# A change to a kernel

A Trainium2 kernel in raw Bass. Each change is traced through the code before it is run; then its result is given, and at the end why.

## The inputs

From the reference program:

~~~python
D_MODEL = 1024
BATCH = 1
SEQ = 512
DEPTH = 2
DEC_BATCH = 1
DEC_SEQ = 32
PAST_LEN = 256
CHUNK = 64
D_MIX = D_MODEL
D_POOL = D_MIX // 4
POOL_WINDOWS = (2, 4, 8, 16)
POOL_GROUP = D_POOL // len(POOL_WINDOWS)
POOL_HIST = max(POOL_WINDOWS) - 1
D_CONF = (D_MIX - D_POOL) // 2
CONF_WIDTH = 31
D_SC = D_MIX - D_POOL - D_CONF
SC_WIDTH = 3
D_IN = D_POOL + 2 * D_CONF + 3 * D_SC
PEER_HEADS = 8
PEER_NKEYS = 128
PEER_EXPERTS = PEER_NKEYS * PEER_NKEYS
PEER_TOPK = 16
PEER_DKEY = 128
PEER_DHALF = PEER_DKEY // 2
PEER_BLOCK = 128
EPS = 1e-6
kernel_name = 'hybrid_pool_conformer_shortconv_peer_step'
_drawn_inputs = setup_inputs
def setup_inputs(seed: int = 0) -> dict:
    key = jax.random.key(seed)
    ks = jax.random.split(key, 24)
    def nrm(k, shape, scale):
        return jax.random.normal(k, shape, jnp.float32) * scale
    return {
        'x_prompt': nrm(ks[0], (BATCH, SEQ, D_MODEL), 1.0),
        'x_sample': nrm(ks[1], (DEC_BATCH, DEC_SEQ, D_MODEL), 1.0),
        'state_pool': nrm(ks[2], (DEPTH, DEC_BATCH, POOL_HIST, D_POOL), 1.0),
        'state_dwconv': nrm(ks[3], (DEPTH, DEC_BATCH, CONF_WIDTH - 1, D_CONF), 0.5),
        'state_shortconv': nrm(ks[4], (DEPTH, DEC_BATCH, SC_WIDTH - 1, D_SC), 1.0),
        'g_mix': 1.0 + nrm(ks[5], (DEPTH, D_MODEL), 0.02),
        'w_in': nrm(ks[6], (DEPTH, D_MODEL, D_IN), D_MODEL ** -0.5),
        'w_pool': nrm(ks[7], (DEPTH, len(POOL_WINDOWS), POOL_GROUP, POOL_GROUP), POOL_GROUP ** -0.5),
        'pool_scale': 1.0 + nrm(ks[8], (DEPTH, D_POOL), 0.02),
        'w_dw': nrm(ks[9], (DEPTH, CONF_WIDTH, D_CONF), CONF_WIDTH ** -0.5),
        'b_dw': nrm(ks[10], (DEPTH, D_CONF), 0.02),
        'ln_g': 1.0 + nrm(ks[11], (DEPTH, D_CONF), 0.02),
        'ln_b': nrm(ks[12], (DEPTH, D_CONF), 0.02),
        'w_sc': nrm(ks[13], (DEPTH, SC_WIDTH, D_SC), SC_WIDTH ** -0.5),
        'w_out': nrm(ks[14], (DEPTH, D_MIX, D_MODEL), D_MIX ** -0.5),
        'g_ffn': 1.0 + nrm(ks[15], (DEPTH, D_MODEL), 0.02),
        'w_q': nrm(ks[16], (DEPTH, D_MODEL, PEER_HEADS * PEER_DKEY), D_MODEL ** -0.5),
        'sub_keys': nrm(ks[17], (DEPTH, PEER_HEADS, 2, PEER_NKEYS, PEER_DHALF), PEER_DHALF ** -0.5),
        'expert_u': nrm(ks[18], (DEPTH, PEER_EXPERTS, D_MODEL), D_MODEL ** -0.5),
        'expert_v': nrm(ks[19], (DEPTH, PEER_EXPERTS, D_MODEL), PEER_HEADS ** -0.5),
        'g_final': 1.0 + nrm(ks[20], (D_MODEL,), 0.02),
    }
def setup_inputs(seed=0):
    import zlib
    import numpy as np
    out = dict(_drawn_inputs(seed))
    spreads = {}
    factors = {'ln_b': 2.804, 'g_final': 2.953}
    for name, (base, spread) in spreads.items():
        noise = np.random.default_rng([zlib.crc32(name.encode()), seed]).standard_normal(out[name].shape)
        drawn = base * np.exp(spread * noise) if base else spread * noise
        out[name] = __import__('jax').numpy.asarray(drawn.astype(out[name].dtype))
    for name, factor in factors.items():
        out[name] = (out[name] * factor).astype(out[name].dtype)
    return out
~~~

## The kernel

This version passes the check below. Parts that the changes do not touch are left out, as marked.

~~~python
import math
from contextlib import ExitStack
import concourse.bass as bass
from concourse import mybir
ALU = mybir.AluOpType
ACT = mybir.ActivationFunctionType
AX = mybir.AxisListType
F32 = mybir.dt.float32
U32 = mybir.dt.uint32
I32 = mybir.dt.int32
P = 128
RING = 13
GROUP = 8
TICKS = 42
EPS = 1e-6
LOWEST = -3.0e38
NORM, NORM_ROWS, TURN_X, HT_SET, PROJ_A, PROJ_B, GATE_SIGMOID, HISTORY, GLU = 0, 1, 2, 3, 4, 6, 6, 6, 7
CONV, PROJ_C, KEEP_B, POOLING, TURN_B, POOL_MIX, SH_COPY, POOL_KEEP, SHORT, MEAN, CENTRE = 8, 8, 9, 9, 10, 10, 11, 11, 12, 12, 13
OUT_A, OUT_B, SQUARE, VAR, SCALE, SILU, REPEAT, OUT_C, STATES, X1 = 13, 14, 14, 15, 16, 17, 18, 18, 19, 19
# ... lines 20 to 25 stand in the diff
U_QUARTERS = ([8] * 4 + [16] * 2 + [6, 6, 1, 1, 1, 1, 8, 8] + [2] * 8 + [3, 3, 4, 3, 3],
              [4] * 8 + [2, 2, 2, 2, 8, 8, 4, 4] + [4, 6, 6, 8, 8] + [5, 5, 5, 6, 6, 5])
V_CLOSE = [2, 3, 3, 4, 4, 4] + [4] * 6 + [2] * 3
V_QUARTERS = ([0] * 5 + [32, 0, 2, 5, 5, 5, 5, 1, 1, 0, 2, 2, 1, 1, 1, 1, 2, 2, 2, 3, 3, 2] + V_CLOSE,
              [0] * 9 + [6, 6, 6, 2, 2, 2, 2, 0, 2, 1, 2, 1, 2, 2, 2, 3, 3, 2] + V_CLOSE)
# ... lines 31 to 37 stand in the diff
V_CONV = [1] * 8 + [6] * 4 + [0] * 13 + V_LATE
V_SHORT = [0.5] * 8 + [6] * 4 + [0] * 13 + V_LATE
V_LIGHT = [1] * 8 + [4] * 4 + [0.5] * 13 + V_LATE
V_OWN = {0: V_QUARTERS[0], 1: V_QUARTERS[1], 2: V_CONV, 3: V_LIGHT, 4: V_ALONE, 5: V_SHORT, 6: V_LIGHT, 7: V_ALONE, 8: V_SHORT}
U_END = [27, 27, 26, 26, 8, 26, 26, 8, 26, 26]
GELU, WEIGH, TURN = 0, 1, 2
V_PLAN = {0: [(0, 42, 0, 0, 128)], 1: [(0, 42, 1, 0, 96)],
          2: [(0, 25, 1, 96, 128), (29, 42, 2, 0, 56)],
          3: [(0, 25, 2, 56, 84), (25, 35, 2, 84, 128)], 4: [(0, 36, 3, 0, 128), (37, 42, 4, 0, 14)],
          5: [(1, 14, 4, 14, 32), (29, 42, 5, 0, 56)],
          6: [(0, 25, 5, 56, 84), (25, 35, 5, 84, 128)], 7: [(0, 36, 6, 0, 128), (37, 42, 7, 0, 14)],
          8: [(1, 14, 7, 14, 32), (29, 42, 8, 0, 56)], 9: [(0, 25, 8, 56, 128), (29, 42, 9, 0, 48)],
# ... lines 50 to 57 left out
def build(nc, A, O):
    DEPTH, D = A["g_mix"].shape
    SEQ, LS = A["x_prompt"].shape[1], A["x_sample"].shape[1]
    DP, DC, DSC = A["state_pool"].shape[3], A["state_dwconv"].shape[3], A["state_shortconv"].shape[3]
    HP, HC, HS = A["state_pool"].shape[2], A["state_dwconv"].shape[2], A["state_shortconv"].shape[2]
    NE = A["expert_u"].shape[1]
    HEADS, NK, DH = A["sub_keys"].shape[1], A["sub_keys"].shape[3], A["sub_keys"].shape[4]
    TOPK = 16
    KPICK = HEADS * TOPK
    DC8 = D // P
    CP, CC, CS = DP // P, DC // P, DSC // P
# ... lines 69 to 75 left out
    assert (CP, CC, CS, DC8, KPICK, NK, DH, COPIES, SPICK) == (2, 3, 3, 8, 128, 128, 64, 4, 32)
    assert sorted(ORDER) == [(l, k) for l in range(DEPTH) for k in range(TILES)]
    def layer(m):
        return ORDER[m][0]
# ... lines 80 to 83 left out
    def width(m):
        return LS if is_sample(m) else P
# ... lines 86 to 97 left out
    def upto(m, part=QUARTERS - 1):
        return QUARTERS + m if m else part + 1
    def weighed(m, part=QUARTERS - 1):
# ... lines 101 to 109 left out
    def above(m):
        return ORDER.index((layer(m) - 1, ORDER[m][1]))
# ... lines 112 to 118 left out
    def u_at(n, tick):
        if 0 <= n < QUARTERED:
            return [("u", n, r) for r in range(sum(U_QUARTERS[n][:tick]), sum(U_QUARTERS[n][:tick + 1]))]
        return [("u", n, r) for r in share(U_LONG if U_END[n] > 8 else U_WEIGHT, 0, U_END[n], 0, picks(n), tick)] if 0 <= n < ITEMS else []
# ... lines 123 to 125 left out
    def merged(some, others):
        both = [((i + 0.5) / len(part), p, key) for p, part in enumerate((some, others)) for i, key in enumerate(part)]
        return [key for _, _, key in sorted(both)]
    def opening():
        first, second = ([key for tick in ticks for key in u_at(0, tick)] for ticks in (range(4), range(4, 6)))
        some = [key for tick in range(6) for key in v_at(0, tick)]
        return first[:-PARKED - 1] + merged(first[-PARKED - 1:], some[:PARKED]) + merged(second, some[PARKED:])
    FETCHES = opening() + [key for n in range(ITEMS + 1) for tick in range(0 if n else 6, TICKS)
                           for key in v_at(n, tick) + u_at(n, tick)]
    AT = {key: i for i, key in enumerate(FETCHES)}
    assert len(AT) == sum(picks(v) + width(v) for v in range(ITEMS))
# ... lines 137 to 142 left out
    def last_v(v):
        return "v", v, width(v) - 1
# ... lines 145 to 149 left out
    def per_band(v):
        return width(v) // 4
    def bands(v):
        return 4 if is_sample(v) else 1
    def spread(v):
        return P if is_sample(v) else width(v)
    GROUPS = [(v, g) for v in range(ITEMS) for g in range(width(v) // GROUP)]
    def groups_at(n, tick):
        after = v_at(n, tick + 1) if tick + 1 < TICKS else v_at(n + 1, 0)
# ... lines 159 to 162 left out
    def weighed_at(n, tick):
        return [p for p in range(QUARTERS) if n < QUARTERED and tick == GELU_AT[n][p]]
    def loads_at(n, tick):
        return [(i, v) for i, (_, v, at, _) in enumerate(X_PLAN) if at == (n, tick)]
    def sums_at(n, tick):
        return [(i, v) for i, (what, v, _, at) in enumerate(X_PLAN) if at == (n, tick) and what != "norm"]
    def norms_at(n, tick):
        return [(i, v) for i, (what, v, _, at) in enumerate(X_PLAN) if at == (n, tick) and what != "sum"]
# ... lines 171 to 176 left out
    def banded(v, turned):
        size = width(v) // bands(v)
# ... lines 179 to 194 left out
    with ExitStack() as ctx:
# ... lines 196 to 199 left out
        def sem(name):
            return ctx.enter_context(nc.semaphore(name))
# ... lines 202 to 211 left out
        work = sb("work", [P, 1440])
        zbuf = sb("zbuf", [P, CC, HC + P])
# ... lines 214 to 223 left out
        best = sb("best", [P, KPICK])
        ident = sb("ident", [P, P])
# ... lines 226 to 229 left out
        chan = sb("chan", [P, DEPTH, CC, HC + 1 + 3 + HS + 1])
# ... lines 231 to 238 left out
        NCH = HC + 1 + 3 + HS + 1
        TAP, BIAS, LNG, LNB, STAP = 0, HC + 1, HC + 2, HC + 3, HC + 4
        TAP_LOADS = ((0, 16), (16, 24), (24, 28), (28, HC + 1))
        FIRST_TAPS = HC + 1 - 8
        PARTS = ((0, 3), (3, 5), (5, 7), (7, 8))
        upper = work[:, 0:1024]
        zc = work[:, 0:384].rearrange("p (c t) -> p c t", c=CC)
        sig = work[:, 384:768].rearrange("p (c t) -> p c t", c=CC)
        lnstd = work[:, 384:512]
        win_a = work[:, 384:384 + CP * (HP + P)].rearrange("p (c t) -> p c t", c=CP)
        win_b = work[:, 672:672 + CP * (HP + P)].rearrange("p (c t) -> p c t", c=CP)
        pdif = work[:, 960:1216].rearrange("p (c t) -> p c t", c=CP)
        shc = yT[:, CP + CC:DC8, :]
        qT = work[:, 0:1024].rearrange("p (h t) -> p h t", t=P)
        prod = rows[:, 5:9, :].rearrange("p r d -> p (r d)")[:, 0:(HC + 1) * P].rearrange("p (k t) -> p k t", t=P)
        prod01 = rows[:, 9:11, :].rearrange("p r d -> p (r d)").rearrange("p (k c t) -> p k c t", c=2, t=P)
        qT0 = rows[:, RING - 1, :].rearrange("p (h t) -> p h t", t=P)
        cand = work[:, 0:512].rearrange("p (h a b) -> p h a b", h=2, a=TOPK)
        left = work[:, 512:1024]
        onehot = [work[:, o:o + 512].rearrange("p (h s m) -> p h s m", h=2, s=TOPK) for o in (0, 512)]
        tv = work[:, 1024:1088].rearrange("p (h q k) -> p h q k", h=2, q=2)
        ti = work[:, 1088:1152].bitcast(U32).rearrange("p (h q k) -> p h q k", h=2, q=2)
        tif = work[:, 1152:1216].rearrange("p (h q k) -> p h q k", h=2, q=2)
        bj = work[:, 1216:1248].bitcast(U32).rearrange("p (h k) -> p h k", h=2)
        ab = work[:, 1248:1312].bitcast(U32).rearrange("p (q h k) -> p q h k", q=2, h=2)
        abf = work[:, 1312:1376].rearrange("p (q h k) -> p q h k", q=2, h=2)
        ij = work[:, 1376:1440].rearrange("p (q h k) -> p q h k", q=2, h=2)
# ... lines 266 to 275 left out
        p_conv = tri(psB[:, 0:384])
        p_mean, p_var = psB[:, 0:128], psB[:, 128:256]
        p_ya = tri(psB[:, 512:768])
        q0 = [tri(ps[:, o:o + 256]) for ps in (psB, psH) for o in (0, 512)]
        def scores0(pair, h, half, kept=False):
            o = 512 * half + 256 * (pair == 3) + NK * h
            return (psA, acc, x_out if kept else psB, x_out if kept else psB)[pair][:, o:o + NK]
        ids_turned = [psA[:, 0:LS], acc[:, 0:LS], psA[:, 0:LS], psA[:, 512:512 + LS]]
        between, last_place = psB[:, 768:768 + LS], psH[:, 0:LS]
        coef_turned = [[acc[:, 512:512 + LS], psA[:, 0:LS], between, last_place], [between] * 3 + [last_place]]
        p_u0 = tri(psH[:, 0:256])
        FIRST_STD = 14
        first_scale = stat[:, FIRST_STD + 1:FIRST_STD + 2]
# ... lines 289 to 294 stand in the diff
                       [(mbuf, c, HS) for c in range(CS)]
        s_const = sem("consts_made")
        s_ones = sem("vector_consts_made")
        s_prm = sem("taps_loaded")
        s_gn = sem("gains_loaded")
        s_gnT = sem("gains_turned")
        s_gnS = sem("gains_stored")
        s_u0 = sem("first_u_made")
        s_pAt = sem("u_val_gate_by_token_made")
        s_pAc = sem("u_val_gate_by_token_copied")
        s_p2 = sem("first_tap_products_made")
        s_pp = sem("first_tap_products_halved")
# ... lines 307 to 327 left out
        s_qry = sem("queries_made")
        s_sc2 = sem("last_scores_made")
        s_sck = sem("first_tile_last_scores_kept")
        s_hst = sem("states_loaded")
        s_hstT = sem("states_turned")
        s_hist = sem("histories_set")
        s_x = sem("x_loaded")
        s_std1 = sem("x_std")
        s_inv1 = sem("x_std_inverted")
        s_xn = sem("x_normed")
        s_t1 = sem("x_turned")
        s_hT = sem("hT_set")
# ... lines 340 to 345 stand in the diff
        s_var = sem("ln_sum_sq")
        s_lstd = sem("ln_std")
        s_xhat = sem("ln_normed")
        s_pd = sem("pool_diff")
        s_ya = sem("pool_mixed")
        s_sh = sem("s_h_copied")
        s_yp = sem("yT_pool_set")
        s_yb = sem("yT_conf_set")
        s_yc = sem("yT_short_set")
        s_yr = sem("yT_conf_repeated")
        s_nst = sem("new_states_turned")
        s_nsc = sem("new_states_copied")
# ... lines 358 to 395 left out
        def rows_of(m):
            k = ORDER[m][1]
            return slice(k * P, k * P + width(m))
        def x_source(m):
            if layer(m):
# ... lines 401 to 409 left out
        def _(sp):
            def load_params():
# ... lines 412 to 419 left out
                for name, r in (("b_dw", BIAS), ("ln_g", LNG), ("ln_b", LNB)):
# ... lines 421 to 440 left out
            def load_x(m):
# ... lines 442 to 446 left out
                if layer(m):
                    sp.wait_ge(s_xost, stored(above(m)))
                for q in range(loads(m)):
                    n = width(m)
                    sp.dma_start(xb[q * n:(q + 1) * n, :], x_source(m)).then_inc(s_x, 16)
            def load_states(m):
                l = layer(m)
                sp.wait_ge(s_idsT, upto(m - 1))
                sp.dma_start(upper[0:HP, 0:DP], A["state_pool"][l, 0]).then_inc(s_hst, 16)
                sp.dma_start(upper[0:HC, DP:DP + DC], A["state_dwconv"][l, 0]).then_inc(s_hst, 16)
                sp.dma_start(upper[0:HS, DP + DC:D], A["state_shortconv"][l, 0]).then_inc(s_hst, 16)
            def store_states(m):
                l, o = layer(m), "sample" if is_sample(m) else "prompt"
                sp.wait_ge(s_nsc, state_count(m))
                sp.dma_start(O["new_pool_" + o][l, 0], upper[0:HP, 0:DP]).then_inc(s_nso, 16)
                sp.dma_start(O["new_dwconv_" + o][l, 0], upper[0:HC, DP:DP + DC]).then_inc(s_nso, 16)
                sp.dma_start(O["new_shortconv_" + o][l, 0], upper[0:HS, DP + DC:D]).then_inc(s_nso, 16)
            def mixer(m, tick):
# ... lines 465 to 468 left out
                if tick == X1:
                    sp.wait_ge(s_x1, m + 1)
                    sp.dma_start(x_mid[rows_of(m), :], xb[0:width(m), :]).then_inc(s_xst, 16)
# ... lines 472 to 478 left out
            def edges(n, tick):
# ... lines 480 to 499 left out
                if n == SWITCH:
                    before = sum(layer(m) == 0 for m in range(ITEMS))
# ... lines 502 to 538 left out
        def _(pool):
# ... lines 540 to 548 left out
            def first_conv():
# ... lines 550 to 552 left out
                add_halves(prod[:, 16:HC + 1, :], HC + 1 - 16)
                nc.gpsimd.tensor_tensor(zc[:, CC - 1, :], prod[:, 0, :], prod[:, 16, :], ALU.add).then_inc(s_c2, 1)
                pool.wait_ge(s_p2, 3)
                add_halves(prod01, HC + 1 - FIRST_TAPS)
                pool.sem_inc(s_c1, 1)
            nc.gpsimd.memset(w_pool[:, :, :], 0.0).then_inc(s_wpz, 1)
            nc.gpsimd.memset(ident[:, :], 0.0).then_inc(s_const, 1)
            nc.gpsimd.iota(iota_i[:, :], pattern=[[1, TOPK]], base=0, channel_multiplier=0).then_inc(s_const, 1)
            pool.wait_ge(s_const, 2)
            nc.gpsimd.affine_select(out=ident[:, :], in_=ident[:, :], compare_op=ALU.not_equal, fill=1.0,
                                    base=0, pattern=[[-1, P]], channel_multiplier=1).then_inc(s_const, 1)
            first_conv()
            for at, (kind, m, i) in enumerate(FETCHES):
                j = at % RING
# ... lines 567 to 577 left out
                if at == RING - 1:
                    pool.wait_ge(s_sc2, 1)
                if at >= RING:
                    pool.wait_ge(s_free[j], at // RING)
# ... lines 582 to 585 left out
        def _(act):
# ... lines 587 to 592 left out
            def rms_std(src, junk, out, n, done):
                step(nc.scalar.activation(junk, src, ACT.Square, accum_out=stat[0:n, out:out + 1]))
                settle()
                nc.scalar.activation(stat[0:n, out + 1:out + 2], stat[0:n, out:out + 1], ACT.Sqrt,
                                     bias=eps[0:n, :], scale=1.0 / D).then_inc(done, 1)
            def norm_rows(m, col, inverted, done):
                act.wait_ge(inverted, m + 1)
                if m and col == 0:
                    act.wait_ge(s_h, m)
                nc.scalar.activation(xn, xb[:, :], ACT.Copy, scale=stat[:, col + 1:col + 2]).then_inc(done, 1)
            def keep_keys():
                act.wait_ge(s_ktT, 1)
                nc.scalar.copy(keys[:, :, :].rearrange("p h n -> p (h n)"), acc[:, :]).then_inc(s_kset, 1)
# ... lines 606 to 611 stand in the diff
                if tick == NORM:
                    act.wait_ge(s_x, x_loads(m))
                    if m:
                        act.wait_ge(s_idsT, upto(m - 1, 0))
                    rms_std(xb[:, :], psA[:, :], 0, P, s_std1)
                if tick == NORM_ROWS:
                    norm_rows(m, 0, s_inv1, s_xn)
                if tick == PROJ_A + 1 and m:
                    act.wait_ge(s_pAt, m)
                    if m == 1:
                        act.wait_ge(s_ids, routed(0, QUARTERS - 1))
                    nc.scalar.copy(upper, psB[:, :]).then_inc(s_pAc, 1)
# ... lines 624 to 629 stand in the diff
                if tick == (SH_COPY if m else KEEP_B):
                    if m:
                        act.wait_ge(s_pB, m)
                    else:
                        act.wait_ge(s_pC, 1)
                    nc.scalar.copy(shc[:, :, 0:L], p_sh[:, :, 0:L]).then_inc(s_sh, 1)
                if tick == POOL_KEEP:
                    act.wait_ge(s_ya, m + 1)
                    for c in range(CP):
                        step(nc.scalar.activation(yT[:, c, 0:L], p_ya[:, c, 0:L], ACT.Copy,
# ... lines 640 to 645 stand in the diff
                if tick == VAR:
                    act.wait_ge(s_var, m + 1)
                    nc.scalar.activation(lnstd[:, 0:L], p_var[:, 0:L], ACT.Sqrt, bias=eps[:, :],
                                         scale=1.0 / DC).then_inc(s_lstd, 1)
                if tick == SILU:
                    act.wait_ge(s_xhat, m + 1)
                    for c in range(CC):
                        step(nc.scalar.activation(yT[:, CP + c, 0:L], zc[:, c, 0:L], ACT.Silu,
                                                  bias=chan[:, l, c, LNB:LNB + 1], scale=chan[:, l, c, LNG:LNG + 1]))
                    settle()
                    act.sem_inc(s_yb, 1)
                if tick == STD2:
# ... lines 658 to 660 left out
                    else:
                        rms_std(xb[:, :], work[:, 0:D], FIRST_STD, P, s_std2)
# ... lines 663 to 667 left out
                if tick == SCORES:
# ... lines 669 to 672 left out
                    for q in range(2):
                        cols = slice(512 * q, 512 * q + 512)
                        nc.scalar.copy(xb[:, cols], psB[:, cols]).then_inc(s_qt, 1)
                    for q in range(2):
                        act.wait_ge(s_qtT, turned(m, q))
                        nc.scalar.copy(qT[:, 4 * q:4 * q + 4, :], tri(psA[:, 512 * q:512 * q + 512]))\
# ... lines 679 to 681 left out
            def exponents(m, part):
                act.wait_ge(s_e, upto(m, part))
                logit = best[:, columns(m, part, 1)]
                if m:
                    nc.scalar.activation(logit, logit, ACT.Exp).then_inc(s_exp, 1)
                else:
                    act.wait_ge(s_inv2, 1)
                    nc.scalar.activation(logit, logit, ACT.Exp, scale=first_scale).then_inc(s_exp, 1)
            def gelu_of(n, part=0):
# ... lines 691 to 694 left out
                else:
                    nc.scalar.activation(dots[:, cols], dots[:, cols], ACT.Gelu, scale=first_scale).then_inc(s_gelu, 1)
            def keep_coefficients(n):
                act.wait_ge(s_cturn, weighed(n))
                nc.scalar.copy(coefT[:, n % 2, 0:width(n)], psH[:, 0:width(n)]).then_inc(s_cT, 1)
            def keep_quarter(n, part):
                act.wait_ge(s_cturn, weighed(n, part))
                nc.scalar.copy(coefT[:, n, LS * part:LS * (part + 1)], coef_turned[n][part]).then_inc(s_cT, 1)
            def keep_scores():
                act.wait_ge(s_sc2, 1)
                act.wait_ge(s_k1st, 16)
                nc.scalar.copy(x_out[:, :], psB[:, :]).then_inc(s_sck, 1)
            def lay_out_quarter(v, g):
# ... lines 708 to 713 left out
                for q in range(COPIES):
# ... lines 715 to 717 left out
                    step(nc.scalar.copy(dst, src[:, 2 * g4:2 * g4 + 2, :]))
                settle()
                act.sem_inc(s_strip, 1)
            def lay_out(v, g):
# ... lines 722 to 726 left out
                if v == QUARTERED and g < 2:
                    for q in range(1, COPIES):
                        step(nc.scalar.copy(laid_off(q)[:, k % 2 * GROUP:(k % 2 + 1) * GROUP], strip[:, 0:GROUP]))
                    settle()
                dst, src = laid[:, k % 2 * GROUP:(k % 2 + 1) * GROUP], coefT[:, v % 2, 0:width(v)]
                dst = dst.rearrange("p (b a) -> p b a", a=4)
                src = src.rearrange("p (a b) -> p b a", a=4)[:, g * GROUP // 4:(g + 1) * GROUP // 4, :]
                nc.scalar.copy(dst, src).then_inc(s_strip, 1)
            def final_std(i, v):
# ... lines 736 to 740 left out
                rms_std(x_out[0:n, :], work[0:n, 0:D], final_column(v), n, s_fstd)
            def root_table():
                nc.scalar.activation(junk[:, :], eps[:, :], ACT.Sqrt)
            def first_products():
                act.wait_ge(s_z, 1)
                act.wait_ge(s_prmS, 1)
                step(nc.scalar.activation(prod[:, 0, :], zbuf[:, CC - 1, 0:P], ACT.Identity,
                                          bias=chan[:, 0, CC - 1, BIAS:BIAS + 1], scale=chan[:, 0, CC - 1, 0:1]))
                for k in range(1, HC + 1):
# ... lines 750 to 752 left out
                    step(nc.scalar.activation(prod[:, k, :], zbuf[:, CC - 1, k:k + P], ACT.Copy,
                                              scale=chan[:, 0, CC - 1, k:k + 1]))
                settle()
                act.sem_inc(s_p2, 1)
                for k in range(FIRST_TAPS, HC + 1):
                    for c in range(CC - 1):
                        step(nc.scalar.activation(prod01[:, k - FIRST_TAPS, c, :], zbuf[:, c, k:k + P], ACT.Copy,
                                                  scale=chan[:, 0, c, k:k + 1]))
                settle()
                act.sem_inc(s_p2, 1)
            def first_queries():
                for pair in range(HEADS // 2):
                    act.wait_ge(s_qry, pair + 1)
                    nc.scalar.copy(qT0[:, 2 * pair:2 * pair + 2, :], q0[pair])\
                        .then_inc(s_qT, 1)
            act.dma_start(xb[:, :], x_source(0)).then_inc(s_x, 16)
            for j, (k, e) in enumerate(PARTS):
# ... lines 770 to 780 left out
                    keep_keys()
                if tick == NORM2:
                    keep_second_keys()
            first_queries()
            keep_scores()
            exponents(0, 0)
            for n in range(ITEMS + 2):
                for tick in range(TICKS):
                    if (n, tick) == (0, 3):
                        exponents(0, 1)
                    if (n, tick) == (0, 5):
                        exponents(0, 2)
# ... lines 793 to 799 stand in the diff
                        keep_coefficients(v)
                    for i, v in norms_at(n, tick):
# ... lines 802 to 807 stand in the diff
                        else:
                            lay_out(v, g)
        @block.tensor
        def _(pe):
            def turn(out, in_, n=P):
                return nc.tensor.transpose(out, in_, ident[0:n, 0:n])
            def turn_tile(m, out, in_):
                if not is_sample(m):
                    return turn(out[:, 0:P], in_[:, :])
                for q in range(COPIES):
                    r = slice(q * LS, (q + 1) * LS)
                    last = nc.tensor.matmul(out[r, 0:LS], in_[r, 0:SPICK], ident[r, r], start=True, stop=True)
                return last
            def turn_quarter(out, in_, part):
                for q in range(COPIES):
                    last = nc.tensor.matmul(out[q * LS:(q + 1) * LS, :], in_[:, SPICK * part:SPICK * (part + 1)],
                                            ident[:, :].rearrange("p (j q) -> p q j", q=COPIES)[:, q, :],
# ... lines 825 to 841 left out
            def taps():
                pe.wait_ge(s_prm, 16 * (len(TAP_LOADS) + 4))
                for l in range(DEPTH):
                    for c in range(CC):
                        o = (l * CC + c) * 64
# ... lines 847 to 856 left out
            def project_out(m, c, start, stop):
                pe.wait_ge(s_wout, 16 * (layer(m) + 1))
# ... lines 859 to 865 left out
            def project(m, dst, first, k):
                pe.wait_ge(s_win[k // 2], 16 * (layer(m) + 1))
                for c in range(DC8):
                    o = first + c * P
                    last = nc.tensor.matmul(dst[:, c * P:c * P + width(m)], w_in[:, k, o:o + P], hT[:, k, 0:width(m)],
                                            start=k == 0 and c % 4 == 0, stop=k == DC8 - 1, skip_group_check=True)
                return last
            def mixer(m, tick):
                l = layer(m)
                L = width(m)
                if tick == NORM:
                    if is_sample(m):
                        pe.wait_ge(s_hst, 48 * samples(m))
                        for i, (_, _, n) in enumerate(STATE_CHUNKS):
# ... lines 880 to 892 left out
                if tick in (PROJ_A, PROJ_A + 1):
                    for k in range(4 * (tick - PROJ_A), 4 * (tick - PROJ_A) + 4):
                        pe.wait_ge(s_win[k // 2], 16 * (l + 1))
                        for half in (0, 512):
                            last = nc.tensor.matmul(psB[:, half:half + 512], hT[:, k, :], w_in[:, k, half:half + 512],
                                                    start=k == 0, stop=k == DC8 - 1, skip_group_check=True)
# ... lines 899 to 908 left out
                    pe.wait_ge(s_idsT, QUARTERS)
                    pe.wait_ge(s_cT, weighed(0, 1))
                if m and tick in (PROJ_B, PROJ_B + 1):
                    for k in range(4 * (tick - PROJ_B), 4 * (tick - PROJ_B) + 4):
                        for half in (0, 512):
                            nc.tensor.matmul(psA[:, half:half + 512], hT[:, k, :], w_in[:, k, D + half:D + half + 512],
                                             start=k == 0, stop=k == DC8 - 1, skip_group_check=True)
                        if k < DC8 - 1:
                            yield
                if tick == PROJ_C:
                    pe.wait_ge(s_z, m + 1)
                    for k in range(DC8):
# ... lines 921 to 926 stand in the diff
                        last = turn(psA[:, c * P:(c + 1) * P], hT[:, c, :])
                    last.then_inc(s_pB, 1)
                    yield
                if tick == POOL_MIX:
                    if m == 2:
                        pe.wait_ge(s_cT, weighed(1, 0))
                    pe.wait_ge(s_wp, 16 * (l + 1) * len(WINDOWS))
                    pe.wait_ge(s_pd, m + 1)
                    for c in range(CP):
                        last = nc.tensor.matmul(p_ya[:, c, 0:L], w_pool[:, c, :], pdif[:, c, 0:L],
                                                start=True, stop=True)
                    last.then_inc(s_ya, 1)
# ... lines 939 to 944 stand in the diff
                    last.then_inc(s_mean, 1)
                if tick == OUT_A:
                    pe.wait_ge(s_yc, m + 1)
                    project_out(m, 0, True, False)
                    yield
                    project_out(m, 1, False, False)
                if tick == OUT_B:
                    project_out(m, 5, False, False)
                    yield
                    project_out(m, 6, False, False)
                if tick == VAR:
                    pe.wait_ge(s_sq, m + 1)
                    for c in range(CC):
                        last = nc.tensor.matmul(p_var[:, 0:L], ones[:, :], sig[:, c, 0:L],
                                                start=c == 0, stop=c == CC - 1)
# ... lines 960 to 962 left out
                if tick == OUT_C:
                    if outputs_state(m):
                        pe.wait_ge(s_lstd, m + 1)
                        for i, (buf, c, n) in enumerate(STATE_CHUNKS):
                            last = turn(psB[0:n, i * P:(i + 1) * P], buf[:, c, L:L + n])
# ... lines 968 to 994 left out
                if tick in (QUERY, QUERY + 1):
# ... lines 996 to 998 left out
                    for k in range(4 * (tick - QUERY), 4 * (tick - QUERY) + 4):
                        for half in (0, 512):
                            last = nc.tensor.matmul(psB[:, half:half + 512], hT[:, k, :], w_q[:, k, half:half + 512],
                                                    start=k == 0, stop=k == DC8 - 1, skip_group_check=True)
# ... lines 1003 to 1006 left out
                if tick == SCORES:
# ... lines 1008 to 1017 left out
                    for q, dst, made in ((0, psB, s_sc), (1, psA, s_sc2)):
                        yield
                        pe.wait_ge(s_qT, copied(m, q))
                        for h in range(4 * q, 4 * q + 4):
                            for half in range(2):
                                r = slice(half * DH, (half + 1) * DH)
                                to, t, o = dst, slice(0, P), 512 * half + NK * (h % 4)
                                if is_sample(m):
                                    to, t, o = psB, slice(h // 2 * LS, (h // 2 + 1) * LS), 512 * half + NK * (h % 2)
                                last = nc.tensor.matmul(to[t, o:o + NK], qT[r, h, t], keys[r, h, :],
# ... lines 1028 to 1047 left out
            def add_tokens(some):
                for _, v, i in some:
                    at = AT["v", v, i]
# ... lines 1051 to 1059 left out
                    first = (k % 2 * GROUP + i % GROUP + 1) * LS - 1 - (QUARTERS * b if v < QUARTERED else b)
                    start, stop = i < 4, i + 4 >= width(v)
                    parts, n = max(2, sections(v)), sections(v)
                    for s in range(parts):
                        g, c, e = (a + 4 // n * s) % 4, D // parts * s, D // parts * (s + 1)
                        last = nc.tensor.matmul(acc[LS * g:LS * (g + 1), c:e], strip[:, first:first + LS],
                                                rows[:, at % RING, c:e], start=start, stop=stop,
                                                skip_group_check=True)
                    last.then_inc(s_free[at % RING], 1)
            def first_projection():
                pe.wait_ge(s_hT, 1)
                def gated(part):
                    pe.wait_ge(s_win[part], 16)
                    for k in range(*PARTS[part]):
                        for c in range(CP, DC8):
                            last = nc.tensor.matmul(psB[:, c * P:(c + 1) * P], w_in[:, k, c * P:(c + 1) * P], hT[:, k, :],
                                                    start=k == 0 and c in (CP, 4), stop=k == DC8 - 1,
                                                    skip_group_check=True)
                    return last
                def pooled(part):
                    for k in range(*PARTS[part]):
                        for c in range(CP):
                            last = nc.tensor.matmul(p_u0[:, c, :], w_in[:, k, c * P:(c + 1) * P], hT[:, k, :],
                                                    start=k == 0 and c == 0, stop=k == DC8 - 1, skip_group_check=True)
# ... lines 1084 to 1097 left out
            def first_queries():
                pe.wait_ge(s_hT2a, 1)
                pe.wait_ge(s_wq, 16)
                def queries(pair):
                    for k in range(DC8):
                        if k == 4 and pair == 0:
                            pe.wait_ge(s_hT2, 1)
                        for h in (2 * pair, 2 * pair + 1):
                            last = nc.tensor.matmul(q0[pair][:, h % 2, :], w_q[:, k, h * P:(h + 1) * P], hT[:, k, :],
                                                    start=k == 0 and h % 2 == 0, stop=k == DC8 - 1,
                                                    skip_group_check=True)
# ... lines 1109 to 1154 left out
            for n in range(ITEMS + 1):
                for tick in range(TICKS):
# ... lines 1157 to 1161 left out
                    if (n, tick) == (0, GELU_AT[0][0] + 1):
                        turn_quarter_coefficients(0, 0)
                    for part in weighed_at(n, tick):
                        if part and not (n, tick) == (0, GELU_AT[0][0]):
# ... lines 1166 to 1171 left out
                    some = 8 if (n, tick) == (0, 5) else 4
                    if n + 1 < ITEMS:
                        for _ in mixer(n + 1, tick):
                            if tokens:
                                add_tokens(tokens[:some])
                                tokens = tokens[some:]
                    for i in range(0, len(tokens), some):
                        add_tokens(tokens[i:i + some])
                    if (n, tick) == (1, GELU_AT[1][0]):
                        turn_quarter_coefficients(1, 0)
        @block.vector
        def _(dve):
# ... lines 1184 to 1193 left out
            def consts():
# ... lines 1195 to 1201 left out
                for g, w in enumerate(WINDOWS):
# ... lines 1203 to 1213 left out
                dve.wait_ge(s_gnS, 1)
            def channels():
                dve.wait_ge(s_prmT, 1)
                nc.vector.tensor_copy(
                    chan[:, :, :, :].rearrange("p l c r -> p (l c) r"),
                    acc[:, 0:DEPTH * CC * 64].rearrange("p (g r) -> p g r", r=64)[:, :, 0:NCH]).then_inc(s_prmS, 1)
                dve.wait_ge(s_prmS, 1)
            def invert_std(col, n=P):
                return nc.vector.reciprocal(stat[0:n, col + 1:col + 2], stat[0:n, col + 1:col + 2])
            def scale_turned(ps_src, l, first, c=0, e=DC8):
                return nc.vector.tensor_tensor(
                    hT[:, c:e, :], ps_src[:, c * P:e * P].rearrange("p (c t) -> p c t", t=P),
# ... lines 1226 to 1236 stand in the diff
                        if k == 0:
                            step(nc.vector.tensor_scalar(p_conv[:, c, 0:L], z, w, chan[:, l, c, BIAS:BIAS + 1],
                                                         ALU.mult, ALU.add))
                        else:
                            to = zc if k == HC else p_conv
                            step(nc.vector.scalar_tensor_tensor(out=to[:, c, 0:L], in0=z, scalar=w,
                                                                in1=p_conv[:, c, 0:L], op0=ALU.mult, op1=ALU.add))
            def histories(m):
                for buf, h in ((zbuf, HC), (ubuf, HP), (mbuf, HS)):
                    if first_tile(m):
                        chain(nc.vector.memset(buf[:, :, 0:h], 0.0))
# ... lines 1248 to 1250 left out
            def pool_windows(m):
                L = width(m)
                E = HP + L
# ... lines 1254 to 1260 left out
                for g, w in enumerate(WINDOWS):
                    r, c = slice(64 * (g % 2), 64 * (g % 2) + 64), g // 2
                    step(nc.vector.scalar_tensor_tensor(
                        out=pdif[r, c, 0:L], in0=sums[g][r, c, HP:E], scalar=1.0 / w,
# ... lines 1265 to 1275 left out
            def repeat(first, end):
                step(nc.vector.tensor_copy(
                    yT[:, first:end, LS:P].rearrange("p c (q t) -> p c q t", t=LS),
                    yT[:, first:end, 0:LS].unsqueeze(2).to_broadcast([P, end - first, COPIES - 1, LS])))
            def short_conv(m):
                l, L = layer(m), width(m)
# ... lines 1282 to 1284 left out
                step(nc.vector.tensor_tensor(mbuf[:, 0:2, HS:HS + L], p_sc01[:, :, 0:L], shc[:, 0:2, 0:L], ALU.mult))
                dve.wait_ge(s_yp, m + 1)
                step(nc.vector.tensor_tensor(mbuf[:, 2:3, HS:HS + L], p_sc2[:, :, 0:L], shc[:, 2:3, 0:L], ALU.mult))
                settle()
                yield
                for k in range(HS + 1):
                    for c in range(CS):
                        x, w = mbuf[:, c, k:k + L], chan[:, l, c, STAP + k:STAP + k + 1]
                        settle(CS - 1 if k else 0)
                        if k == 0:
                            step(nc.vector.tensor_scalar(sums[:, c, 0:L], x, w, None, ALU.mult))
                        else:
                            step(nc.vector.scalar_tensor_tensor(out=(shc if k == HS else sums)[:, c, 0:L], in0=x, scalar=w,
                                                                in1=sums[:, c, 0:L], op0=ALU.mult, op1=ALU.add))
                settle()
                chain(nc.vector.tensor_tensor(yT[:, CP + CC:DC8, 0:L], p_sb[:, :, 0:L], shc[:, :, 0:L], ALU.mult))
                if is_sample(m):
                    dve.wait_ge(s_yp, m + 1)
                    repeat(0, CP)
                    repeat(CP + CC, DC8)
                    settle()
                dve.sem_inc(s_yc, 1)
            def top16(some):
                back = len(some) - 1
                n = 512 // len(some)
                rest = [left[:, i * n:i * n + values.shape[-1]] for i, (values, _, _) in enumerate(some)]
                for values, out_v, _ in some:
                    step(nc.vector.max(out_v[:, 0:8], values))
                for values, out_v, out_i in some:
# ... lines 1314 to 1316 left out
                for (values, out_v, _), r in zip(some, rest):
                    step(nc.vector.match_replace(r, out_v[:, 0:8], values, LOWEST))
                yield
                for (_, out_v, _), r in zip(some, rest):
                    settle(back)
                    step(nc.vector.max(out_v[:, 8:16], r))
                for (_, out_v, out_i), r in zip(some, rest):
# ... lines 1324 to 1326 left out
            def top_keys(m, pair):
                q = pair // 2
                src = psA if q else psB
                some = [(h, half) for h in range(2) for half in range(2)]
# ... lines 1331 to 1337 left out
                yield from top16([(src[:, o:o + NK] if m else scores0(pair, h, half, True), tv[:, h, half, :], ti[:, h, half, :])
                                  for h, half in some for o in (512 * half + NK * (2 * (pair % 2) + h),)])
                chain(nc.vector.tensor_copy(tif[:, :, :, :], ti[:, :, :, :]))
            def top_sums(m, pair):
# ... lines 1342 to 1346 left out
                yield from top16([(cand[:, h, :, :].rearrange("p a b -> p (a b)"),
                        best[:, (2 * pair + h) * TOPK:(2 * pair + h + 1) * TOPK], bj[:, h, :])
                       for h in range(2)])
            def experts(m, pair):
# ... lines 1351 to 1376 left out
                chain(nc.vector.tensor_scalar(ids[:, o:o + SPICK], idf[m][:, o:o + SPICK],
                                              float(layer(m) * NE), None, ALU.add))
                dve.sem_inc(s_ids, 1)
            def logits(m, part=0):
                cols = columns(m, part, 1)
                heads = (cols.stop - cols.start) // TOPK
                b3 = best[:, cols].rearrange("p (h k) -> p h k", k=TOPK)
# ... lines 1384 to 1387 left out
            def turned_ids(m):
# ... lines 1389 to 1391 left out
                chain(nc.vector.tensor_scalar(idsT[:, m % 2, 0:width(m)], psA[:, 0:width(m)], float(layer(m) * NE),
                                              None, ALU.add))
                dve.sem_inc(s_idsT, 1)
            def turned_quarter(part):
                dve.wait_ge(s_iT, upto(0, part))
                chain(nc.vector.tensor_scalar(idsT[:, 0, LS * part:LS * (part + 1)], ids_turned[part],
                                              float(layer(0) * NE), None, ALU.add))
                dve.sem_inc(s_idsT, 1)
            def softmax(m, part=0):
                cols = columns(m, part, 1)
                heads = (cols.stop - cols.start) // TOPK
                b3 = best[:, cols].rearrange("p (h k) -> p h k", k=TOPK)
# ... lines 1404 to 1442 left out
            def mixer(m, tick):
                l, L = layer(m), width(m)
# ... lines 1445 to 1447 left out
                if tick == HT_SET:
                    if is_sample(m):
# ... lines 1450 to 1452 left out
                        step(nc.vector.tensor_copy(zbuf[:, :, 0:HC], ph[:, CP:CP + CC, 0:HC]))
                        step(nc.vector.tensor_copy(mbuf[:, :, 0:HS], ph[:, CP + CC:DC8, 0:HS]))
# ... lines 1455 to 1459 left out
                if tick == HISTORY:
# ... lines 1461 to 1465 left out
                    step(nc.vector.tensor_copy(ubuf[:, :, HP:HP + L], (p_u if m else p_u0)[:, :, 0:L]))
                    if m == 0:
                        settle()
                if tick == GLU:
                    dve.wait_ge(s_sig, m + 1)
                    chain(nc.vector.tensor_tensor(zbuf[:, :, HC:HC + L], p_val[:, :, 0:L], sig[:, :, 0:L], ALU.mult))
                    dve.sem_inc(s_z, 1)
# ... lines 1473 to 1475 left out
                if CONV <= tick < CONV + CONV_TICKS:
                    yield from taps(m, (taps_of if m else first_taps_of)(tick))
                    if tick == CONV + CONV_TICKS - 1:
                        settle()
                        if m == 0:
                            dve.wait_ge(s_c1, 1)
                            chain(nc.vector.tensor_tensor(zc[:, 0:CC - 1, :], p_conv[:, 0:CC - 1, :], prod01[:, 0, :, :],
# ... lines 1483 to 1487 left out
                if tick == CENTRE:
                    dve.wait_ge(s_mean, m + 1)
                    nc.vector.scalar_tensor_tensor(
                        out=zc[:, :, 0:L], in0=p_mean[:, 0:L].unsqueeze(1).to_broadcast([P, CC, L]),
                        scalar=-1.0 / DC, in1=zc[:, :, 0:L], op0=ALU.mult, op1=ALU.add).then_inc(s_d, 1)
                if tick == SCALE:
                    dve.wait_ge(s_lstd, m + 1)
                    chain(nc.vector.reciprocal(lnstd[:, 0:L], lnstd[:, 0:L]))
                    nc.vector.tensor_tensor(zc[:, :, 0:L], zc[:, :, 0:L],
                                            lnstd[:, 0:L].unsqueeze(1).to_broadcast([P, CC, L]), ALU.mult)\
                        .then_inc(s_xhat, 1)
                if tick == REPEAT and is_sample(m):
                    dve.wait_ge(s_yb, m + 1)
                    repeat(CP, CP + CC)
                    settle()
                    dve.sem_inc(s_yr, 1)
                if tick == STATES and outputs_state(m):
                    dve.wait_ge(s_nst, state_count(m))
                    dve.wait_ge(s_yb, m + 1)
                    for n, cols in ((HP, slice(0, DP)), (HC, slice(DP, DP + DC)), (HS, slice(DP + DC, D))):
# ... lines 1508 to 1580 left out
            for tick in (CONV, CONV + 1, CONV + 2, SHORT, CONV + 3):
# ... lines 1582 to 1639 left out
~~~

## The check

Each version is built for the chip and then run in the instruction-level simulator with its race detector on. The run must end, and the outputs must be finite and agree with the reference within bounds. A version can fail by a data race, a semaphore race, a deadlock, NaN or inf, wrong values, a read of memory that it has not written, or a refusal by the build. The simulator fills memory that was never written with NaN and refuses most reads of bytes that still belong to an earlier tile.

## Change 1, to the kernel above

~~~diff
--- before.py
+++ after.py
@@ -20,6 +20,8 @@
 STD2, NORM2, TURN_X1, HT2_SET, QUERY, SCORES, ROUTE, FINISH, LOAD_X = 20, 21, 22, 23, 24, 26, 27, 39, 28
 TURN_H = 40
 CONV_TICKS = 4
+SHARED = 3
+PIECE = 4
 QUARTERS = 4
 QUARTERED = 2
 GELU_AT = ((4, 6, 14, 27), (8, 16, 21, 27))
@@ -31,7 +33,7 @@
 PARKED = 3
 ORDER = [(0, 0), (0, 1), (0, 2), (0, 3), (0, 4), (1, 0), (1, 1), (1, 4), (1, 2), (1, 3)]
 U_WEIGHT = [0, 5, 5, 6, 7, 7, 7, 7] + [0] * 34
-U_LONG = [0, 6, 6, 7, 7, 8, 7, 8, 0, 0, 0, 0, 1, 6, 6] + [5] * 9 + [7, 7] + [0] * 16
+U_LONG = [0, 5, 5, 6, 6, 6, 6, 6, 5, 5, 5, 5, 4, 4, 4] + [4] * 9 + [6, 6] + [0] * 16
 V_WEIGHT = [4, 3, 3, 2, 3, 3, 3, 3, 6, 7, 7, 7, 6] + [2] * 11 + [3, 3, 3, 5] + [5] * 11 + [3, 3, 3]
 V_ALONE = [2, 2, 2, 2, 3, 3, 3, 3, 7, 8, 7, 7, 5, 2, 3, 2, 3, 2, 4, 2, 2, 2, 2, 2, 6, 6, 2] + [4] * 8 + [2, 0, 4, 4, 2, 2, 2]
 V_LATE = [3, 3, 3, 5] + [5] * 10 + [3, 3, 3]
@@ -289,6 +291,10 @@
         TAPS = HC // CONV_TICKS + 1
         def taps_of(tick):
             return range(TAPS * (tick - CONV), min(TAPS * (tick - CONV + 1), HC + 1))
+        products = [zc[:, c, :] for c in range(SHARED)] + [best[:, :], work[:, 1216:1216 + P]]
+        def shared_taps(m, tick):
+            first = SHARED * (HC + 1) * (m - 1)
+            return [(first + SHARED * k + c, k, c) for k in taps_of(tick) for c in range(SHARED)]
         def first_taps_of(tick):
             return range(6 * (tick - CONV), min(6 * (tick - CONV + 1), FIRST_TAPS))
         STATE_CHUNKS = [(ubuf, c, HP) for c in range(CP)] + [(zbuf, c, HC) for c in range(CC)] + \
@@ -340,6 +346,9 @@
         s_sig = sem("gate_sigmoid")
         s_z = sem("glu_set")
         s_zc = sem("conv_done")
+        s_tp = sem("tap_products_made")
+        s_ts = sem("tap_products_added")
+        s_zk = sem("conv_sums_copied")
         s_mean = sem("ln_sum")
         s_d = sem("ln_centred")
         s_sq = sem("ln_squared")
@@ -606,6 +615,23 @@
             def keep_second_keys():
                 act.wait_ge(s_ktT, 2)
                 nc.scalar.copy(x_out[:, :], psA[:, :]).then_inc(s_k1, 1)
+            def tap_products(m, tick):
+                l, L = layer(m), width(m)
+                if tick == CONV:
+                    act.wait_ge(s_z, m + 1)
+                for i, k, c in shared_taps(m, tick):
+                    if i >= len(products):
+                        act.wait_ge(s_ts, i - len(products) + 1)
+                    to, z, w = products[i % len(products)][:, 0:L], zbuf[:, c, k:k + L], chan[:, l, c, k:k + 1]
+                    if k == 0:
+                        nc.scalar.activation(to, z, ACT.Identity, bias=chan[:, l, c, BIAS:BIAS + 1], scale=w)\
+                            .then_inc(s_tp, 1)
+                    else:
+                        nc.scalar.activation(to, z, ACT.Copy, scale=w).then_inc(s_tp, 1)
+            def keep_conv(m):
+                L = width(m)
+                act.wait_ge(s_ts, SHARED * (HC + 1) * m)
+                nc.scalar.copy(zc[:, 0:SHARED, 0:L], p_conv[:, 0:SHARED, 0:L]).then_inc(s_zk, 1)
             def mixer(m, tick):
                 l = layer(m)
                 L = width(m)
@@ -624,6 +650,8 @@
                 if tick == GATE_SIGMOID:
                     act.wait_ge(s_pA, m + 1)
                     nc.scalar.activation(sig[:, :, 0:L], p_gate[:, :, 0:L], ACT.Sigmoid).then_inc(s_sig, 1)
+                if m and CONV <= tick < CONV + CONV_TICKS:
+                    tap_products(m, tick)
                 if tick == KEEP_B and m:
                     act.wait_ge(s_pC, m + 1)
                     nc.scalar.copy(hT[:, :, :], tri(psA[:, :])).then_inc(s_pBc, 1)
@@ -640,6 +668,8 @@
                                                   scale=gain[:, l, 2 * DC8 + c:2 * DC8 + c + 1]))
                     settle()
                     act.sem_inc(s_yp, 1)
+                    if m:
+                        keep_conv(m)
                 if tick == SQUARE:
                     act.wait_ge(s_d, m + 1)
                     nc.scalar.activation(sig[:, :, 0:L], zc[:, :, 0:L], ACT.Square).then_inc(s_sq, 1)
@@ -793,7 +823,8 @@
                         exponents(0, 3)
                     for part in weighed_at(n, tick):
                         gelu_of(n, part)
-                        keep_quarter(n, part)
+                        if (n, tick) != (1, GELU_AT[1][0]):
+                            keep_quarter(n, part)
                     for v in ended(n, tick, GELU):
                         gelu_of(v)
                     for v in ended(n, tick, TURN):
@@ -802,6 +833,8 @@
                         final_std(i, v)
                     if n + 1 < ITEMS:
                         mixer(n + 1, tick)
+                    if (n, tick) == (1, GELU_AT[1][0]):
+                        keep_quarter(1, 0)
                     for v, g in groups_at(n, tick):
                         if v < QUARTERED:
                             lay_out_quarter(v, g)
@@ -921,6 +954,13 @@
                         last = nc.tensor.matmul(p_sc2[:, 0, 0:L], w_in[:, k, 2 * D:D_IN], hT[:, k, 0:L],
                                                 start=k == 0, stop=k == DC8 - 1)
                     last.then_inc(s_pC, 1)
+                if m and CONV <= tick < CONV + CONV_TICKS:
+                    for at, (i, k, c) in enumerate(shared_taps(m, tick)):
+                        if at % PIECE == 0 and (at or tick == CONV):
+                            yield
+                        pe.wait_ge(s_tp, i + 1)
+                        nc.tensor.matmul(p_conv[:, c, 0:L], ident[:, :], products[i % len(products)][:, 0:L],
+                                         start=k == 0 and c == 0, stop=k == HC, skip_group_check=True).then_inc(s_ts, 1)
                 if tick == TURN_B and m:
                     pe.wait_ge(s_pBc, m)
                     for c in range(DC8):
@@ -939,6 +979,8 @@
                 if tick == MEAN:
                     pe.wait_ge(s_yp, m + 1)
                     pe.wait_ge(s_zc, m + 1)
+                    if m:
+                        pe.wait_ge(s_zk, m)
                     for c in range(CC):
                         last = nc.tensor.matmul(p_mean[:, 0:L], ones[:, :], zc[:, c, 0:L],
                                                 start=c == 0, stop=c == CC - 1)
@@ -1226,11 +1268,12 @@
                     gain[:, l, first + c:first + e].unsqueeze(2).to_broadcast([P, e - c, P]), ALU.mult)
             def taps(m, some):
                 l, L = layer(m), width(m)
-                chunks = CC if m else CC - 1
-                for k in some:
-                    if k % 3 == 2:
+                own = range(SHARED, CC) if m else range(CC - 1)
+                chunks = len(own)
+                for k in some if own else ():
+                    if m or k % 3 == 2:
                         yield
-                    for c in range(chunks):
+                    for c in own:
                         z = zbuf[:, c, k:k + L]
                         w = chan[:, l, c, k:k + 1]
                         settle(chunks - 1 if k else 0)
~~~

### Trace

1. Inventory of the diff, in order.
 - `SHARED = 3`, `PIECE = 4`; `U_LONG` now has u rows at ticks 8 to 11.
 - `products`: five slots, `zc[:, 0..2]`, `best`, `work[:, 1216:1344]`; `shared_taps` numbers the products.
 - Semaphores `s_tp`, `s_ts`, `s_zk`.
 - ScalarE: `tap_products` at ticks 8 to 11, `keep_conv` after POOL_KEEP, and `keep_quarter(1, 0)` moved behind `mixer(2, 8)`.
 - TensorE: identity matmuls into `p_conv` (`psB[:, 0:384]`), and a wait on `s_zk` in MEAN.
 - VectorE: `own` is empty for m above 0.

2. Numbering. HC = 30 and CONV_TICKS = 4, so TAPS = 8 and the ticks take taps 0-7, 8-15, 16-23 and 24-30, 31 in all. Each tile has 93 products. For m = 1, `first` is 0: tick 8 has i = 0..23, tick 9 has 24..47, tick 11 has 72..92. For m = 2, `first` is 93, in slot 93 % 5 = 3. Numbering stays continuous, including m = 9, which ends at 836.

3. Slot handshake. Products 0 to 4 need no `s_ts`. Product 5 reuses slot 0 and waits `s_ts >= 1`, the completion of matmul 0. Product 93 waits for 89, matmul 88, the previous user of slot 3. TensorE waits `s_tp >= i + 1`, attached to the ACTIVATE itself. Each semaphore has one incrementing engine, and neither is cleared in the printed lines. No ambiguous wait appears.

4. Accumulation. Can the flags lose a partial sum? `start=k == 0 and c == 0` clears psB bank 0 once per tile. Matmuls for c = 1, 2 at k = 0 find clear bits and overwrite; taps 1 to 30 add. The Trainium skill's PSUM page describes this idiom for groups on disjoint columns. An intervening start in that bank would break it. During ticks 8 to 11 the printed TensorE writes are PROJ_C (before tap 0 in tick 8), TURN_B in psA, POOL_MIX in `psB[:, 512:768]`, and tokens in `acc`; quarter (1, 0) goes to `psB[:, 768:800]`, bank 1. The address of `p_sc2` is left out, but PROJ_C is issued before the first tap, so its start cannot clear tap sums.

5. Bank 0 readers. Might VectorE still read `p_val` there when tap 0 writes? ScalarE waits `s_z >= m + 1`, raised after GLU's chained multiply, and TensorE needs `s_tp`. That closes GLU. At the end, `keep_conv` waits `s_ts >= 93 * m`; MEAN waits `s_zk >= m` before `p_mean` writes bank 0. Could SHORT's read of `p_sc2` meet `keep_conv` in one bank? In the old code MEAN writes bank 0 without waiting for SHORT, so a `p_sc2` there would already have collided; the passing layout therefore puts it elsewhere.

6. Is the sum delivered before use? `keep_conv` copies `p_conv` over `zc`, whose product slots have all been read once `s_ts` is 93m. VectorE raises `s_zc` early with no work behind it, but MEAN also waits `s_zk`, and CENTRE waits `s_mean`. The bias enters once, through `ACT.Identity` at k = 0. `keep_conv(1)` makes `s_zk` 1 and MEAN of m = 1 asks for 1; m = 9 asks for 9.

7. `zbuf` now has ScalarE readers. The next tile rewrites it from VectorE. VectorE has by then passed CENTRE's `s_mean`, hence `s_zk`, hence all products. No write runs past them.

8. `work` columns. `win_a` is 384:670, `win_b` 672:958, `pdif` 960:1216. Slot 4 starts at 1216 and ends at 1344, over `bj`, `ab` and half of `abf`, routing scratch of ticks 27 onward. Slots 0 to 2 lie under `upper`, whose turns precede `s_pA`, the sigmoid and `s_z`. Pooling therefore runs beside the products without overlap.

9. `best`. Does it still hold needed weights at tick 8? Item 0's exponents are issued by ticks 3 and 5, and later routing rewrites `best` from tick 28. The softmax output and the weighing operand are in left-out lines. If normalised weights stayed in `best`, quarters weighed at ticks 14 and 27 would be ruined. The printed lines do not show that operand; this remains the main doubt, but not a demonstrated fault.

10. Circular waits at (1, 8). `turn_quarter_coefficients(1, 0)` is issued after TensorE's `mixer(2, 8)`, whose matmuls need ScalarE's products. With `keep_quarter` in its old place ScalarE would block first; the diff puts it after `mixer(2, 8)`. `gelu_of(1, 0)` stays ahead and needs 32 u rows: 4 × 8 = 32 by tick 7, so it needs nothing of tick 8. POOL_MIX of m = 2 waits for that copy at tick 10, later on both queues.

11. Other blocking. Items 4 and 7 have `U_END` 8, so turns may fall in the conv ticks; their TensorE place is left out, with only the (1, 0) turn printed behind the mixer. KEEP_B at tick 9 waits `s_pC` from tick 8, and TURN_B at tick 10 waits KEEP_B. Tokens between pieces use strips laid out by the end of the previous ScalarE tick; `lay_out` follows the tick's products. Ring rows of v(t) depend on consumers of earlier fetches. No cycle emerges.

12. Sample tile, L = 32: slots are cut to `[:, 0:L]`, `p_conv` likewise, and the copy reads only `0:L`. Operands are fp32; ScalarE writes SBUF and reads PSUM, both legal. The new `U_LONG` has nonzero weight in its 26 live ticks; `share` distributes the picks.

13. Weighing. The riskiest new access is ScalarE's write to `best` at tick 8, ordered by `act.wait_ge(s_z, m + 1)` behind VectorE's earlier work; only a hidden late reader would spoil it. All printed orders close, so a pass is expected, with wrong values as the chief alternative and a hang at a coefficient turn next.

Verdict before the run: it passes the check (chance of passing: 75 in 100).

### Result

The version passed the check. It also gave the right result on a Trainium2 chip.

## Why change 1 passed

A near version deadlocked:

~~~text
DeadlockException: Deadlock detected!
simulate(): machine quiescent with 45 timeline(s) still parked — deadlock:
  core 0 I-13241: parked on SemWait { wait: SyncWait { sync_type: semaphore, id: 150, ant_name: Some("tap_products_made"), wait_mode: sem_ge_imm, wait_value: Some(94), wait_reg: None }, receive_overhead_ns: 29 }
  core 0 I-1563: parked on SemWait { wait: SyncWait { sync_type: semaphore, id: 208, ant_name: Some("row_done_4"), wait_mode: sem_ge_imm, wait_value: Some(23), wait_reg: None }, receive_overhead_ns: 8 }
[cut]
~~~

From that version to this one:

~~~diff
--- before.py
+++ after.py
@@ -824,5 +824,6 @@
                     for part in weighed_at(n, tick):
                         gelu_of(n, part)
-                        keep_quarter(n, part)
+                        if (n, tick) != (1, GELU_AT[1][0]):
+                            keep_quarter(n, part)
                     for v in ended(n, tick, GELU):
                         gelu_of(v)
@@ -833,4 +834,6 @@
                     if n + 1 < ITEMS:
                         mixer(n + 1, tick)
+                    if (n, tick) == (1, GELU_AT[1][0]):
+                        keep_quarter(1, 0)
                     for v, g in groups_at(n, tick):
                         if v < QUARTERED:
~~~

The place most likely to break is tick 8 of item 1. There TensorE runs `mixer(2, 8)`, whose first identity matmul has i = 3 × 31 × 1 = 93 and waits `pe.wait_ge(s_tp, i + 1)`, that is 94. `turn_quarter_coefficients(1, 0)` is issued after that mixer. ScalarE makes product 93 in its own `mixer(2, 8)`.

In the near version, `keep_quarter(1, 0)` stood before that mixer and waited for `s_cturn`. ScalarE therefore waited for the coefficient turn, while TensorE could not reach the turn before product 93. The message shows one half exactly: `tap_products_made` parked at `wait_value: Some(94)`. The ScalarE half is cut from it, so that half is read from the code. The `row_done_4` wait for 23 is likely downstream, on token work that cannot proceed.

This version skips the early call at `(1, GELU_AT[1][0])` and calls `keep_quarter(1, 0)` after `mixer(n + 1, tick)`. Product 93 is then issued before the wait. `gelu_of(1, 0)` stays early, so the turn's input does not depend on the moved call.

The deciding rule comes from the code: two in-order streams must not each stand at a wait for something that the other issues only behind its own present wait.

The trace in hindsight. Step 10 decided it, naming the cycle of which the near run's printed message shows the TensorE half. Its 4 × 8 = 32, step 2's product 93 in slot 3 and step 3's wait for 89 recount correctly.

Step 12 is false: "nonzero weight in its 26 live ticks". `U_LONG` has 14 + 9 + 2 = 25 nonzero entries, tick 0 being zero.

Step 5 infers the bank of `p_sc2` from passing code. Step 9 rests on left-out softmax and weighing lines, and step 11 on left-out turn placements. The simulator pass, and separately the right result on the chip, settle the step 9 and 11 doubts for this version's inputs. The unseen addresses and operands stay unseen.

To carry over. When a change makes one in-order engine feed another inside an existing phase, list every older wait between the two in that phase, and check that each producer is issued before its own engine waits for work queued behind the new consumer.
